# A change to a kernel

A Trainium2 kernel in Tile for eight cores. Each change is traced through the code before it is run; then its result is given, and at the end why.

## The inputs

From the reference program:

~~~python
D_MODEL = 1024
BATCH = 1
SEQ = 512
DEPTH = 2
HEAD_DIM = 64
SB_HEADS = 8
SB_WIDTH = SB_HEADS * HEAD_DIM
CONV_CH = 512
CONV_WIDTH = 3
ATT_HEADS = 16
KV_HEADS = 4
GQA_REP = ATT_HEADS // KV_HEADS
ATT_WIDTH = ATT_HEADS * HEAD_DIM
KV_WIDTH = KV_HEADS * HEAD_DIM
IDX_HEADS = 8
IDX_DIM = 64
TOPK_MAX = 256
REL_BUCKETS = 32
REL_MAX_DIST = 128
FFN_HIDDEN = ((-(-8 * D_MODEL // 3) + 255) // 256) * 256
QBLOCK = 128
EPS = 1e-6
N_EVEN = (DEPTH + 1) // 2
N_ODD = DEPTH // 2
EVEN_IN = 3 * SB_WIDTH + 3 * CONV_CH
ODD_IN = ATT_WIDTH + 2 * KV_WIDTH + IDX_HEADS * IDX_DIM + IDX_DIM + IDX_HEADS
kernel_name = "hybrid_stickbreak_shortconv_dsa_block"
_drawn_inputs = setup_float32
def setup_float32(seed: int = 0) -> dict:
    key = jax.random.key(0)
    ks = jax.random.split(key, 14)
    f32 = jnp.float32
    nrm = lambda k, shape, fan_in: jax.random.normal(k, shape, f32) * fan_in ** -0.5
    return {
        'x': jax.random.normal(ks[0], (BATCH, SEQ, D_MODEL), f32),
        'norm_mix': 1.0 + 0.01 * jax.random.normal(ks[1], (DEPTH, D_MODEL), f32),
        'norm_ffn': 1.0 + 0.01 * jax.random.normal(ks[2], (DEPTH, D_MODEL), f32),
        'ev_w_in': nrm(ks[3], (N_EVEN, D_MODEL, EVEN_IN), D_MODEL),
        'ev_conv_w': nrm(ks[4], (N_EVEN, CONV_WIDTH, CONV_CH), CONV_WIDTH),
        'ev_w_out': nrm(ks[5], (N_EVEN, SB_WIDTH + CONV_CH, D_MODEL), SB_WIDTH + CONV_CH),
        'od_w_in': nrm(ks[6], (N_ODD, D_MODEL, ODD_IN), D_MODEL),
        'od_q_gain': 1.0 + 0.01 * jax.random.normal(ks[7], (N_ODD, HEAD_DIM), f32),
        'od_k_gain': 1.0 + 0.01 * jax.random.normal(ks[8], (N_ODD, HEAD_DIM), f32),
        'od_w_out': nrm(ks[9], (N_ODD, ATT_WIDTH, D_MODEL), ATT_WIDTH),
        'rel_bias': 0.5 * jax.random.normal(ks[10], (REL_BUCKETS, ATT_HEADS), f32),
        'ffn_w_gate': nrm(ks[11], (DEPTH, D_MODEL, FFN_HIDDEN), D_MODEL),
        'ffn_w_up': nrm(ks[12], (DEPTH, D_MODEL, FFN_HIDDEN), D_MODEL),
        'ffn_w_down': nrm(ks[13], (DEPTH, FFN_HIDDEN, D_MODEL), FFN_HIDDEN),
    }
def setup_float32(seed=0):
    import zlib
    import numpy as np
    out = dict(_drawn_inputs(seed))
    spreads = {}
    factors = {'norm_mix': 3.191,
     'norm_ffn': 12.887,
     'od_q_gain': 48.44,
     'od_k_gain': 54.881,
     'rel_bias': 8.0}
    for name, (base, spread) in spreads.items():
        noise = np.random.default_rng([zlib.crc32(name.encode()), seed]).standard_normal(out[name].shape)
        drawn = base * np.exp(spread * noise) if base else spread * noise
        out[name] = __import__('jax').numpy.asarray(drawn.astype(out[name].dtype))
    for name, factor in factors.items():
        out[name] = (out[name] * factor).astype(out[name].dtype)
    return out
def setup_inputs():
    return {k: jnp.asarray(v).astype(jnp.bfloat16) for k, v in setup_float32(0).items()}
~~~

## The kernel

This version passes the check below. Parts that the changes do not touch are left out, as marked.

~~~python
import math
import numpy as np
import ml_dtypes
from contextlib import ExitStack
import concourse.bass as bass
from concourse import mybir
AF = mybir.ActivationFunctionType
ALU = mybir.AluOpType
AX = mybir.AxisListType
BF = mybir.dt.bfloat16
F16 = mybir.dt.float16
F32 = mybir.dt.float32
G = [list(range(8))]
CORE = ("core_a", "core_b", "hbm")
NEG = -1.0e30
EPS = 1e-6
ROUNDS = 7
# ... lines 18 to 31 left out
def _consts():
    i = np.arange(128)
    same = (i[:, None] % 64) == (i[None, :] % 64)
    block = ((i[:, None] // 64) == (i[None, :] // 64))
    ones = np.ones((128, 128))
    anti = ((i[:, None] // 16) == (i[None, :] // 16)) * ((i[:, None] % 16) + (i[None, :] % 16) == 15)
    pairT = np.zeros((128, 128))
    pairT[:64] = same[:64]
    tri = -8.0 * (i[:, None] >= i[None, :])
    cmask = np.where(i[:, None] < i[None, :], 0.0, NEG)
    pairn = same * np.where(i[None, :] < 64, 1.0, -1.0)
    sel = np.zeros((128, 4, 8, 16))
    for c in range(4):
        for f in range(16):
            sel[16 * c + f, c, :, f] = NEG
    cols = [tri, -8.0 * ones, cmask, ones, block, anti, pairT, same, pairn, sel.reshape(128, 512)]
    return np.concatenate(cols, 1).astype(ml_dtypes.bfloat16)
def _constsf():
    i = np.arange(128)
# ... lines 51 to 63 stand in the diff
    x = ins["x"]
    ident_d = nc.inline_tensor(np.eye(128).astype(ml_dtypes.bfloat16), name="ident_c")
    cst_d = nc.inline_tensor(_consts(), name="cst")
    cstf_d = nc.inline_tensor(_constsf(), name="cstf")
    q_i = np.arange(512)
    causal_d = nc.inline_tensor(np.where(q_i[None, :] <= q_i[:, None], 0.0, NEG).astype(ml_dtypes.bfloat16), name="causal")
    onehot = np.zeros((32, 512), np.float32)
    onehot[_bucket_of(511 - q_i), q_i] = 1.0
    onehot_d = nc.inline_tensor(onehot.astype(ml_dtypes.bfloat16), name="onehot")
    es = ExitStack()
    with es:
        W = es.enter_context(tc.sbuf_pool(name="w", bufs=1))
        A = es.enter_context(tc.sbuf_pool(name="a", bufs=1))
        P = es.enter_context(tc.psum_pool(name="p", bufs=1))
        D = es.enter_context(tc.tile_pool(name="d", bufs=1, space=bass.MemoryType.DRAM))
        pid = nc.sync.partition_id()
        def ps(tag, shape=None, dt=F32):
            return P.tile(shape or [128, 512], dt, name="ps_" + tag, tag=tag)
        def sb(name, shape, dt=BF, tag=None):
            return A.tile(shape, dt, name=name, tag=tag or name)
        pin = tc.keep_in_program_order
# ... lines 85 to 94 left out
        xn = [A.tile([128, 1024], BF, name=f"xn{i}", tag=f"og{i}") for i in range(4)]
        ident_t = W.tile([128, 128], BF, name="ident")
        nc.scalar.dma_start(out=ident_t[:], in_=ident_d[:, :])
        ident = ident_t[:]
        gsrc = W.tile([32, 128], BF, name="gsrc")
        nc.scalar.dma_start(out=gsrc[0:16, :], in_=ins["norm_mix"].rearrange("l (k p) -> (l k) p", p=128))
        nc.scalar.dma_start(out=gsrc[16:32, :], in_=ins["norm_ffn"].rearrange("l (k p) -> (l k) p", p=128))
        for t in range(4):
            nc.sync.dma_start(out=xn[t][:], in_=x[0, t * 128:(t + 1) * 128, :])
        w0 = W.tile([128, 8, 6, 64], BF, name="w0")
        win = ins["ev_w_in"]
        for slot, sec in ((0, 0), (1, 3), (2, 1), (3, 4), (5, 2), (4, 5)):
            nc.sync.dma_start(
                out=w0[:, :, slot, :],
                in_=win[0, :, bass.ds(pid * 64 + sec * 512, 64)].rearrange("(k p) c -> p k c", p=128))
        C = W.tile([128, 1664], BF, name="C")
        nc.sync.dma_start(out=C[:, 0:384], in_=cst_d[:, 0:384])
# ... lines 112 to 118 stand in the diff
        nc.sync.dma_start(out=C[:, 384:1664], in_=cst_d[:, 384:1664])
        wo0 = W.tile([128, 8, 1024], BF, name="wo0", tag="wo")
        for hf in range(2):
            for q4 in range(4):
                nc.sync.dma_start(out=wo0[hf * 64:(hf + 1) * 64, 2 * q4:2 * q4 + 2, :],
                                  in_=ins["ev_w_out"][0, hf * 512 + q4 * 128:hf * 512 + (q4 + 1) * 128, :].rearrange("(c p) n -> p c n", p=64))
        wg = W.tile([128, 8, 384], BF, name="wg")
        wu = W.tile([128, 8, 384], BF, name="wu")
        wd = W.tile([128, 3, 1024], BF, name="wd")
# ... lines 128 to 130 left out
        def load_up(l):
            for k in range(4):
                for t_, nm in ((wg, "ffn_w_gate"), (wu, "ffn_w_up")):
                    nc.sync.dma_start(out=t_[:, 2 * k:2 * k + 2, 0:352], in_=ins[nm][l, k * 256:(k + 1) * 256, :].rearrange("(k p) c -> p k c", p=128))
        def load_down(l):
            for k in range(2):
# ... lines 137 to 147 stand in the diff
        gate_d = D.tile([8, 64], BF, name="gate_d")
        def after(n, ap):
            g = nc.sync.dma_start(out=gate_d[n:n + 1, 0:16], in_=ap)
            return tc.issue_after(g.ins)
        epsb = W.tile([128, 1], F32, name="epsb")
        nc.vector.memset(epsb[:], EPS)
        warm = W.tile([128, 512], BF, name="warm")
        nc.vector.memset(warm[:], 0.0)
        def warmup(n, lhsT=None, rhs=None, tag="t1"):
# ... lines 157 to 163 stand in the diff
        xs = [A.tile([128, 1024], BF, name=f"xs{t}", tag=f"hall{t}") for t in range(4)]
        ptb = [ps("z%d" % k, [128, 2, 512], BF) for k in range(4)]
# ... lines 166 to 172 stand in the diff
            nc.scalar.activation(lnv[:, t:t + 1], ss[:, t:t + 1], AF.Ln, bias=epsb[:], scale=1.0 / 1024)
            nc.scalar.activation(rs[:, t:t + 1], lnv[:, t:t + 1], AF.Exp, scale=-0.5)
            nc.vector.tensor_scalar_mul(xs[t][:], xn[t][:], rs[:, t:t + 1])
            for kt in range(8):
                nc.tensor.transpose(ptb[kt // 2][:, kt % 2, t * 128:(t + 1) * 128], xs[t][:, kt * 128:(kt + 1) * 128], ident)
        tc.keep_in_program_order(nc.scalar.preload_act_table(AF.Softplus))
# ... lines 179 to 185 stand in the diff
                nc.scalar.activation(xT[:, kt, :], ptb[kt // 2][:, kt % 2, :], AF.Copy, scale=gT[:, kt:kt + 1])
            else:
                nc.vector.tensor_scalar_mul(xT[:, kt, :], ptb[kt // 2][:, kt % 2, :], gT[:, kt:kt + 1])
        pA, pB, pC = ps("b0"), ps("b1"), ps("t0")
        for pp, sl, pr in ((pA, slice(0, 2), slice(0, 128)), (pB, slice(2, 4), slice(0, 128))):
            for kt in range(8):
                nc.tensor.matmul(pp[pr, :], w0[:, kt, sl, :], xT[:, kt, :], start=kt == 0, stop=kt == 7)
# ... lines 193 to 213 stand in the diff
            for b2 in range(b, 4):
                off = (b2 - b) * 128
                nc.tensor.matmul(z[:, off:], tri if b2 == b else m8, spt[b2][:], start=False, stop=b2 == 3, skip_group_check=True)
        pV = ps("t1", [128, 4, 64])
        for t in range(4):
            for kt in range(8):
                nc.tensor.matmul(pV[:, t, :], xT[:, kt, t * 128:(t + 1) * 128], w0[:, kt, 5, :], start=kt == 0, stop=kt == 7)
        nc.vector.tensor_copy(vS0[:], pV[:])
        pO = ps("b0", [64, 512])
# ... lines 223 to 227 left out
        cat = A.tile([128, 512], BF, name="cat")
# ... lines 229 to 231 left out
        h_ = slice(64, 128)
        nc.vector.tensor_copy(cwf[h_], cw[h_])
        nc.vector.tensor_tensor(out=gg[h_], in0=BT[h_], in1=pC[h_, :], op=ALU.mult)
        nc.vector.tensor_scalar_mul(yy[h_], gg[h_], cwf[h_, 2:3])
        nc.vector.scalar_tensor_tensor(out=yy[h_, 1:512], in0=gg[h_, 0:511], scalar=cwf[h_, 1:2], in1=yy[h_, 1:512], op0=ALU.mult, op1=ALU.add)
        nc.vector.scalar_tensor_tensor(out=yy[h_, 2:512], in0=gg[h_, 0:510], scalar=cwf[h_, 0:1], in1=yy[h_, 2:512], op0=ALU.mult, op1=ALU.add)
        own = lambda ap: ap.rearrange("p (c s f) -> p c s f", c=4, s=8)
        cat4 = cat[:].rearrange("p (s c f) -> p c s f", s=8, c=4)
# ... lines 240 to 245 stand in the diff
        xoT = A.tile([128, 8, 64], BF, name="xoT")
        nc.vector.tensor_copy(xoT[:], pxo[:])
        catR = A.tile([128, 8, 64], BF, name="catR")
        coll(catR[:], cat[:].rearrange("p (s f) -> p s f", s=8), rearrange="R p S f -> S p R f")
        with after(0, catR[0:1, 0, 0:16]):
            load_down(0)
# ... lines 252 to 263 stand in the diff
                self.pn = ps("t1", [128, 64])
                self.xg = sb("xg", [128, 8, 64], F32)
                self.sq = sb("sq", [128, 8, 64], BF)
            def feed(self, xt, kts=(0, 8), rows=(0, 64)):
# ... lines 268 to 274 stand in the diff
                l_ = sb("nl", [128, 64], F32)
                self.r = sb("nr", [128, 64], F32)
                nc.scalar.activation(l_[:], self.pn[:], AF.Ln, bias=epsb[:], scale=1.0 / 1024)
                nc.scalar.activation(self.r[:], l_[:], AF.Exp, scale=-0.5)
            def apply(self, h, kts=(0, 8), rows=(0, 64)):
                (a, b), (c, d) = kts, rows
                nc.vector.tensor_tensor(out=h, in0=self.xg[:, a:b, c:d],
                                        in1=self.r[:, c:d].unsqueeze(1).to_broadcast([128, b - a, d - c]), op=ALU.mult)
        def out_proj(w_, a_, tags, xres, xout, nm):
            for hf in range(2):
                po = ps(tags[hf], [128, 4, 64])
                cs = (4 * hf, 4 * hf + 4)
                for ct in range(*cs):
                    for c in range(8):
                        nc.tensor.matmul(po[:, ct - cs[0], :], w_[:, c, ct * 128:(ct + 1) * 128], a_[:, c, :], start=c == 0, stop=c == 7)
                nc.vector.tensor_tensor(out=xout[:, cs[0]:cs[1], :], in0=po[:], in1=xres[:, cs[0]:cs[1], :], op=ALU.add)
                nm.feed(xout, kts=cs)
        x1 = A.tile([128, 8, 64], F32, name="x1")
        nm = Norm(16, "h0")
        out_proj(wo0, catR, ("b0", "b1"), xoT, x1, nm)
        RC = ((0, 16), (16, 32), (32, 48), (48, 64))
# ... lines 296 to 301 stand in the diff
                h = A.tile([128, 8, b - a], BF, name=f"hs{l}_{i}", tag=f"hs{i}")
                nm.apply(h[:], rows=(a, b))
                hs.append(h)
                halls.append(A.tile([128, 8, 8 * (b - a)], BF, name=f"hall{l}_{i}", tag=f"hall{i}"))
            with tc.collective(replica_groups=G, shared_outs=[t[:] for t in halls] + outs_, sems=NR + sems) as cc:
# ... lines 307 to 313 stand in the diff
                    a, b = RC[i]
                    n = b - a
                    pg = ps(("b0", "z0")[i % 2], [128, 3, 8 * n])
                    pu = ps(("b1", "z1")[i % 2], [128, 3, 8 * n])
                    for m in range(3):
                        for pp, w_ in ((pg, wg), (pu, wu)):
                            for kt in range(8):
                                pin(nc.tensor.matmul(pp[:, m, :], w_[:, kt, m * 128:(m + 1) * 128], halls[i][:, :, kt * n:(kt + 1) * n], start=kt == 0, stop=kt == 7))
                    sg = sb("sg%d" % (i % 2), [128, 3, 8 * n], F32)
                    nc.scalar.activation(sg[:], pg[:], AF.Silu)
                    hd = A.tile([128, 3, 8 * n], BF, name=f"hid{l}_{i}", tag=f"hid{i % 2}")
                    nc.vector.tensor_tensor(out=hd[:], in0=pu[:], in1=sg[:], op=ALU.mult)
                    hds[i] = hd
                front(0)
                for i in range(NR):
                    if i + 1 < NR:
                        front(i + 1)
                    back(cc, i, RC[i][0], RC[i][1], hds[i])
                    if i > 0:
                        fin(cc, i - 1)
                fin(cc, NR - 1)
# ... lines 335 to 364 stand in the diff
            for hf in range(2):
                pd = ps(("z2", "z3")[hf], [128, 4, 8 * n])
                for c in range(4):
                    ct = 4 * hf + c
                    for m in range(3):
                        pin(nc.tensor.matmul(pd[:, c, :], wd[:, m, ct * 128:(ct + 1) * 128], hd[:, m, :], start=m == 0, stop=m == 2))
                pdv = pd[:].rearrange("p c (s f) -> p s c f", s=8)
                if hf == 0:
                    nc.scalar.activation(part[:, :, 0:4, :], pdv, AF.Copy)
                else:
                    nc.vector.tensor_copy(part[:, :, 4:8, :], pdv)
# ... lines 376 to 398 stand in the diff
        pk = ps("z0", [128, 64])
        for kt in range(8):
            nc.tensor.matmul(pk[:], wid[:, kt, :, :], h1[:, kt, :], start=kt == 0, stop=kt == 7)
        kiT = A.tile([128, 64], BF, name="kiT")
        nc.scalar.activation(kiT[:], pk[:], AF.Copy)
        kiA = A.tile([128, 8, 64], BF, name="kiA")
        qi = A.tile([128, 4, 128], BF, name="qi")
        qb = A.tile([128, 8, 128], BF, name="qb")
        nc.gpsimd.memset(qi[:], 0.0)
        nc.gpsimd.memset(qb[:], 0.0)
        gq = W.tile([128, 2], F32, name="gq")
        nc.vector.tensor_scalar_mul(gq[:, 0:1], qkg[:, 0:1], 0.125)
        nc.vector.tensor_tensor(out=gq[:, 1:2], in0=gq[:, 0:1], in1=qkg[:, 1:2], op=ALU.mult)
        kA = A.tile([128, 8, 128], BF, name="kA", tag="xT")
        vD = D.tile([8, 64, 256], BF, name="vD")
        vS = A.tile([128, 4, 256], BF, name="vS")
        kn = A.tile([128, 128], BF, name="kn")
        vO = A.tile([64, 256], BF, name="vO")
# ... lines 417 to 432 stand in the diff
            nc.vector.tensor_scalar_mul(wsel[0:64, :], pwv[0:64, :, 0], sc_)
            nc.vector.tensor_scalar_mul(wsel[64:128, :], pwv[64:128, :, 1], sc_)
            dwt = A.tile([128, 4, 128], BF, name="dwt")
# ... lines 436 to 449 stand in the diff
                else:
# ... lines 451 to 469 stand in the diff
                pss = ps(ptag, [128, n])
                nc.tensor.matmul(pss[:], block, sq_[:, 0:n], start=True, stop=True)
                l_ = sb("hl", [128, 512], F32)
                r_ = sb("hr", [128, 512], F32)
                nc.scalar.activation(l_[:, 0:n], pss[:], AF.Ln, bias=epsb[:], scale=1.0 / 64)
                nc.scalar.activation(r_[:, 0:n], l_[:, 0:n], AF.Exp, scale=-0.5)
                return r_
            with tc.issue_after(last.ins):
                pkk = ps("t0", [128, 128])
                for g in range(2):
                    for kt in range(8):
# ... lines 481 to 483 left out
                pv = ps("z1", [64, 256])
# ... lines 485 to 491 left out
            with tc.issue_after(last.ins):
                pq = ps("b0", [128, 512])
                for j in range(8):
                    for h2 in range(2):
                        c0 = HEADS[j][h2] * 64
                        for kt in range(8):
                            nc.tensor.matmul(pq[h2 * 64:h2 * 64 + 64, j * 64:(j + 1) * 64], w1[:, kt, c0:c0 + 64], h1[:, kt, :], start=kt == 0, stop=kt == 7)
                r_ = head_rstd(pq, 512, "z2", None)
                qs = sb("qs", [128, 512], F32)
                nc.scalar.activation(qs[:], pq[:], AF.Copy)
                for h2 in range(2):
                    s = slice(h2 * 64, h2 * 64 + 64)
                    for gp in range(2):
                        v4 = lambda ap: ap[s, gp * 256:(gp + 1) * 256].rearrange("p (r c f) -> p c r f", r=4, c=4)
                        nc.gpsimd.tensor_tensor(out=qb[s, gp * 4:gp * 4 + 4, s].rearrange("p c (r f) -> p c r f", r=4), in0=v4(qs), in1=v4(r_), op=ALU.mult)
# ... lines 507 to 513 stand in the diff
                    nc.sync.dma_start(out=bias[16 * h:16 * h + 16, 4 * gp:4 * gp + 4, :], in_=ew[:, :, bass.ds(112 - pid * 16, 512)])
            wo1 = W.tile([128, 8, 1024], BF, name="wo1", tag="wo")
            for h2 in range(2):
                for q4 in range(2):
                    r0 = HEADS[4 * q4][h2] * 64
                    for q2 in range(2):
                        nc.sync.dma_start(out=wo1[h2 * 64:(h2 + 1) * 64, 4 * q4 + 2 * q2:4 * q4 + 2 * q2 + 2, :],
                                          in_=ins["od_w_out"][0, r0 + q2 * 128:r0 + (q2 + 1) * 128, :].rearrange("(c p) n -> p c n", p=64))
            load_up(1)
# ... lines 523 to 531 stand in the diff
        cnta = A.tile([128, ROUNDS], F32, name="cnta")
# ... lines 533 to 541 stand in the diff
                nc.scalar.activation(ja[:], psc2[:], AF.Sign, scale=-1.0, bias=thr[:, r, 1:2], accum_out=cnta[:, r:r + 1])
                nc.vector.tensor_scalar(out=jd[:], in0=psc[:], scalar1=thr[:, r, 0:1], scalar2=None, op0=ALU.is_ge, op1=ALU.add, accum_out=cntd[:, r:r + 1])
                pin(nc.vector.tensor_scalar(out=cnd[:, r, 0:1], in0=cntd[:, r:r + 1], scalar1=128.0, scalar2=None, op0=ALU.is_ge))
# ... lines 545 to 560 stand in the diff
            cu = sb("cu", [128, 512], F16)
            vv = sb("vv", [128, 512], BF, tag="catR")
            hi_ = A.tile([128, 1], F32, name="hi_")
            nlt = A.tile([128, 1], F32, name="nlt")
            need = A.tile([128, 1], F32, name="need")
            pin(nc.vector.tensor_tensor(out=hi_[:], in0=lo_, in1=stp(ROUNDS - 1), op=ALU.add))
            pin(nc.vector.tensor_scalar(out=ul[:], in0=psc[:], scalar1=lo_, scalar2=None, op0=ALU.is_lt, op1=ALU.add, accum_out=nlt[:]))
            nc.scalar.activation(us[:], psc2[:], AF.Sign, scale=-1.0, bias=hi_[:])
            nc.vector.scalar_tensor_tensor(out=ee[:], in0=us[:], scalar=0.0, in1=ul[:], op0=ALU.is_gt, op1=ALU.subtract)
            nc.vector.tensor_tensor_scan(out=cu[:], data0=ee[:], data1=warm[:], initial=0.0, op0=ALU.add, op1=ALU.add)
            nc.vector.tensor_scalar(out=need[:], in0=cu[:, 511:512], scalar1=nlt[:], scalar2=-384.0, op0=ALU.add, op1=ALU.add)
            nc.vector.scalar_tensor_tensor(out=vv[:], in0=cu[:], scalar=need[:], in1=ee[:], op0=ALU.is_gt, op1=ALU.mult)
        at = A.tile([128, 8, 64], BF, name="at")
# ... lines 574 to 580 stand in the diff
            for k, gp in enumerate(gps_):
                nc.tensor.matmul(pl[:, k, :], qb[:, 4 * gp + c, :], kA[:, :, gp * 64:(gp + 1) * 64].rearrange("p r (c f) -> p c r f", c=4)[:, 0:c + 1],
                                 start=True, stop=False, skip_group_check=True)
                pin(nc.tensor.matmul(pl[:, k, :], anti, bias[:, 4 * gp + 3 - c, 0:w], start=False, stop=c == 0, skip_group_check=True))
                for m in masks:
                    pin(nc.tensor.matmul(pl[:, k, :], sel[:, c, :], m[0:64, 0:w], start=False, stop=m is masks[-1], skip_group_check=True))
            return pl
# ... lines 588 to 651 stand in the diff
        recf = [A.tile([128, 8, 128], BF, name=f"recf{i}", tag=f"rec{i}") for i in range(NR)]
        outg = [A.tile([128, 8, 128], BF, name=f"outg{i}", tag=f"og{i}") for i in range(NR)]
        def more1(cc, halls):
            nc.vector.tensor_copy(x3b[:], x3[:])
            inc = cc.remote_dma_broadcast_einops(x3r[:], x3b[:], remote_sem=cc.sems[3 * NR], rearrange="R p S f -> S p R f")
            pin_pool()
            cc.wait_inc(cc.sems[3 * NR], inc, acquire=[x3r[:]])
            for i, (a, b) in enumerate(RC):
                nc.vector.tensor_copy(x3c[:, i, 0:8 * (b - a)].rearrange("p (r f) -> p r f", r=8), x3r[:, :, a:b])
        def back1(cc, i, a, b, hd):
# ... lines 662 to 664 left out
                pd = ps(("z2", "z3")[hf])
# ... lines 666 to 672 left out
            inc = cc.remote_dma_broadcast_einops(recf[i][0:n], part[0:n], remote_sem=cc.sems[NR + i], rearrange="R p S f -> S p R f")
            cc.wait_inc(cc.sems[NR + i], inc, acquire=[recf[i][0:n]])
            pin_pool()
        def fin1(cc, i):
            a, b = RC[i]
            n = 8 * (b - a)
            pf = ps(("t0", "t1")[i % 2], [128, 128])
# ... lines 680 to 684 left out
            inc = cc.remote_dma_broadcast_einops(outg[i][0:n], fo[0:n, :], remote_sem=cc.sems[2 * NR + i], repeat="R p f -> S p R f")
            cc.wait_inc(cc.sems[2 * NR + i], inc, acquire=[outg[i][0:n]])
# ... lines 687 to 689 left out
~~~

## The check

Each version is built for the chip and then run in the instruction-level simulator with its race detector on. The run must end, and the outputs must be finite and agree with the reference within bounds. A version can fail by a data race, a semaphore race, a deadlock, NaN or inf, wrong values, a read of memory that it has not written, or a refusal by the build. The simulator fills memory that was never written with NaN and refuses most reads of bytes that still belong to an earlier tile. Tile gives a tile its slot at its first write; tiles of one tag take their slots in the order in which the code first writes them, while other ready work may be reordered; a deadlock over slots is found when the kernel is built.

## Change 1, to the kernel above

~~~diff
--- before.py
+++ after.py
@@ -51,13 +51,14 @@
     same = ((i[:, None] % 64) == (i[None, :] % 64)).astype(float)
     lo = -same * (i[:, None] >= 64)
     half = (i // 64)[:, None]
-    off = np.zeros((128, ROUNDS, 2))
+    off = np.zeros((128, ROUNDS + 1, 2))
     st = np.zeros((128, ROUNDS))
     for r in range(ROUNDS):
-        off[:, r, 0] = (1 + 2 * half[:, 0]) * 5.0 ** -(r + 1)
-        off[:, r, 1] = (2 + 2 * half[:, 0]) * 5.0 ** -(r + 1)
-        st[:, r] = 5.0 ** -(r + 1)
-    return np.concatenate([same, lo, off.reshape(128, -1), st], 1).astype(np.float32)
+        st[:, r] = 1.01 * 5.0 ** -(r + 1)
+        off[:, r, 0] = (1 + 2 * half[:, 0]) * st[:, r]
+        off[:, r, 1] = (2 + 2 * half[:, 0]) * st[:, r]
+    dif = off[:, 1:] - off[:, :-1, 0:1]
+    return np.concatenate([same, lo, off[:, 0] - 0.005, dif.reshape(128, -1), st], 1).astype(np.float32)
 def kernel(tc, ins, outs):
     nc = tc.nc
     out = outs[0]
@@ -112,7 +113,6 @@
         tri, m8, cmask, ones, block, anti, pairT, same, pairn = (C[:, 128 * k:128 * (k + 1)] for k in range(9))
         sel = C[0:64, 1152:1664].rearrange("p (c m) -> p c m", c=4)
         cw = W.tile([128, 3], BF, name="cw")
-        nc.sync.dma_start(out=cw[64:128, :], in_=ins["ev_conv_w"][0].rearrange("t c -> c t"))
         xo = A.tile([64, 1024], BF, name="xo")
         for c in range(4):
             nc.sync.dma_start(out=xo[16 * c:16 * c + 16, :], in_=x[0, bass.ds(pid * 16 + 128 * c, 16), :])
@@ -137,11 +137,17 @@
                 nc.sync.dma_start(out=wd[:, k, :], in_=ins["ffn_w_down"][l, k * 128:(k + 1) * 128, :])
             nc.sync.dma_start(out=wd[0:96, 2, :], in_=ins["ffn_w_down"][l, 256:352, :])
         load_up(0)
-        cstf = W.tile([128, 256 + 3 * ROUNDS], F32, name="cstf")
+        cstf = W.tile([128, 258 + 3 * ROUNDS], F32, name="cstf")
         cm = W.tile([64, 512], BF, name="cm")
         qkg = W.tile([128, 2], BF, name="qkg")
         rb = W.tile([32, 16], BF, name="rb")
         oh = W.tile([32, 512], BF, name="oh")
+        nc.gpsimd.dma_start(out=cw[64:128, :], in_=ins["ev_conv_w"][0].rearrange("t c -> c t"))
+        nc.gpsimd.dma_start(out=rb[:], in_=ins["rel_bias"][:, :])
+        nc.gpsimd.dma_start(out=oh[:], in_=onehot_d[:, :])
+        for hf in range(2):
+            nc.gpsimd.dma_start(out=qkg[hf * 64:(hf + 1) * 64, 0:1], in_=ins["od_q_gain"].rearrange("o d -> d o"))
+            nc.gpsimd.dma_start(out=qkg[hf * 64:(hf + 1) * 64, 1:2], in_=ins["od_k_gain"].rearrange("o d -> d o"))
         w1v = ins["od_w_in"][0].rearrange("(k p) c -> p k c", p=128)
         w1 = W.tile([128, 8, 2120], BF, name="w1")
         wid = W.tile([128, 8, 2, 64], BF, name="wid")
@@ -157,7 +163,7 @@
             pw_ = ps(tag)
             for _ in range(n):
                 nc.tensor.matmul(pw_[:], lhsT if lhsT is not None else warm[:, 0:128], rhs if rhs is not None else warm[:], start=True, stop=True)
-        warmup(14)
+        warmup(10)
         ss = A.tile([128, 4], F32, name="ss")
         lnv = A.tile([128, 4], F32, name="lnv")
         rs = A.tile([128, 4], F32, name="rs")
@@ -166,7 +172,7 @@
         for t in range(4):
             junk = sb("junk%d" % (t % 2), [128, 1024], BF, tag=("hl", "hr")[t % 2])
             if t % 2 == 0:
-                nc.scalar.activation(junk[:], xn[t][:], AF.Square, accum_out=ss[:, t:t + 1])
+                pin(nc.scalar.activation(junk[:], xn[t][:], AF.Square, accum_out=ss[:, t:t + 1]))
             else:
                 nc.vector.scalar_tensor_tensor(out=junk[:], in0=xn[t][:], scalar=1.0, in1=xn[t][:],
                                                op0=ALU.mult, op1=ALU.mult, accum_out=ss[:, t:t + 1])
@@ -179,7 +185,7 @@
         gps = ps("t0", [128, 32], BF)
         nc.tensor.transpose(gps[:], gsrc[:], ident[0:32, 0:32])
         gT = W.tile([128, 32], F32, name="gT")
-        nc.vector.tensor_copy(gT[:], gps[:])
+        pin(nc.vector.tensor_copy(gT[:], gps[:]))
         xT = A.tile([128, 8, 512], BF, name="xT", tag="xT")
         for kt in range(8):
             if kt % 2 == 0:
@@ -193,21 +199,22 @@
         AT = A.tile([128, 512], BF, name="AT")
         BT = A.tile([128, 512], BF, name="BT")
         nc.scalar.activation(AT[:], pA[:], AF.Copy)
-        nc.vector.tensor_copy(BT[:, 0:256], pB[:, 0:256])
-        nc.scalar.activation(BT[:, 256:512], pB[:, 256:512], AF.Copy)
+        nc.vector.tensor_copy(BT[:], pB[:])
         vS0 = A.tile([128, 4, 64], BF, name="vS0")
         zt, spt = [], []
+        for kt in range(4):
+            pin(nc.tensor.matmul(pC[64:128, :], w0[:, kt, 4, :], xT[:, kt, :], start=kt == 0, stop=False))
         for b in range(4):
             n = 512 - 128 * b
             z = ps("z%d" % b, [128, n])
-            nc.tensor.matmul(z[:], BT[0:64, b * 128:(b + 1) * 128], AT[0:64, b * 128:512], start=True, stop=False, skip_group_check=True)
-            nc.tensor.matmul(z[:, 0:128], ident, cmask, start=False, stop=True, skip_group_check=True)
+            pin(nc.tensor.matmul(z[:], BT[0:64, b * 128:(b + 1) * 128], AT[0:64, b * 128:512], start=True, stop=False, skip_group_check=True))
+            pin(nc.tensor.matmul(z[:, 0:128], ident, cmask, start=False, stop=True, skip_group_check=True))
             s_ = sb("sp%d" % b, [128, n], F16)
             nc.scalar.activation(s_[:], z[:], AF.Softplus, scale=0.125)
             zt.append(z)
             spt.append(s_)
-        for kt in range(8):
-            nc.tensor.matmul(pC[64:128, :], w0[:, kt, 4, :], xT[:, kt, :], start=kt == 0, stop=kt == 7)
+        for kt in range(4, 8):
+            pin(nc.tensor.matmul(pC[64:128, :], w0[:, kt, 4, :], xT[:, kt, :], start=False, stop=kt == 7))
         tc.keep_in_program_order(nc.scalar.preload_act_table_set(LNEXP))
         for b in (3, 2, 1, 0):
             z = zt[b]
@@ -240,6 +247,12 @@
         nc.vector.tensor_tensor(out=cat4[h_], in0=own(AT[h_]), in1=own(yy[h_]), op=ALU.mult)
         nc.scalar.activation(cat4[0:64, 0:2], own(pO[:])[:, 0:2], AF.Copy)
         nc.vector.tensor_copy(cat4[0:64, 2:4], own(pO[:])[:, 2:4])
+        ebf = W.tile([16, 1024], BF, name="ebf")
+        eps_ = ps("t1", [16, 512])
+        nc.tensor.matmul(eps_[:], rb[:], oh[:], start=True, stop=True)
+        nc.vector.tensor_copy(ebf[:, 0:512], eps_[:])
+        nc.gpsimd.memset(ebf[:, 512:1024], NEG)
+        ed = D.tile([16, 1024], BF, name="ed")
         pxo = ps("t0", [128, 8, 64], BF)
         for kt in range(8):
             nc.tensor.transpose(pxo[:, kt, :], xo[:, kt * 128:(kt + 1) * 128], ident[0:64, 0:64])
@@ -252,12 +265,7 @@
             nc.sync.dma_start(out=cstf[:], in_=cstf_d[:, :])
             for c in range(4):
                 nc.sync.dma_start(out=cm[16 * c:16 * c + 16, :], in_=causal_d[bass.ds(pid * 16 + 128 * c, 16), :])
-            for hf in range(2):
-                nc.sync.dma_start(out=qkg[hf * 64:(hf + 1) * 64, 0:1], in_=ins["od_q_gain"].rearrange("o d -> d o"))
-                nc.sync.dma_start(out=qkg[hf * 64:(hf + 1) * 64, 1:2], in_=ins["od_k_gain"].rearrange("o d -> d o"))
-            nc.sync.dma_start(out=rb[:], in_=ins["rel_bias"][:, :])
-            nc.sync.dma_start(out=oh[:], in_=onehot_d[:, :])
-        warmup(8, lhsT=cat[:, 0:128], tag="t0")
+        warmup(5, lhsT=cat[:, 0:128], tag="t0")
         class Norm:
             def __init__(self, gcol, name):
                 self.gcol, self.name = gcol, name
@@ -268,7 +276,7 @@
                 (a, b), (c, d) = kts, rows
                 nc.scalar.activation(self.sq[:, a:b, c:d], xt[:, a:b, c:d], AF.Square)
                 for kt in range(a, b):
-                    nc.tensor.matmul(self.pn[:, c:d], ones, self.sq[:, kt, c:d], start=kt == 0, stop=kt == 7, skip_group_check=True)
+                    self.last = nc.tensor.matmul(self.pn[:, c:d], ones, self.sq[:, kt, c:d], start=kt == 0, stop=kt == 7, skip_group_check=True)
                 nc.vector.tensor_tensor(out=self.xg[:, a:b, c:d], in0=xt[:, a:b, c:d],
                                         in1=gT[:, self.gcol + a:self.gcol + b].unsqueeze(2).to_broadcast([128, b - a, d - c]), op=ALU.mult)
             def rstd(self):
@@ -296,6 +304,8 @@
         NR = len(RC)
         def ffn(l, nm, more, back, fin, sems, outs_):
             nm.rstd()
+            with tc.issue_after(nm.last.ins):
+                warmup(8, tag="t0")
             tc.keep_in_program_order(nc.scalar.preload_act_table(AF.Silu))
             hs, halls = [], []
             for i, (a, b) in enumerate(RC):
@@ -307,7 +317,7 @@
                 for i in range(NR):
                     inc = cc.remote_dma_broadcast_einops(halls[i][:], hs[i][:].rearrange("p k f -> p (k f)"), remote_sem=cc.sems[i], repeat="R p f -> S p R f")
                     cc.wait_inc(cc.sems[i], inc, acquire=[halls[i][:]])
-                warmup(6, lhsT=hs[0][:].rearrange("p k f -> p (k f)"), tag="t0")
+                warmup(3, lhsT=hs[0][:].rearrange("p k f -> p (k f)"), tag="t0")
                 more(cc, halls)
                 hds = {}
                 def front(i):
@@ -335,30 +345,14 @@
         x2 = A.tile([128, 8, 64], F32, name="x2")
         recs = [A.tile([128, 8, 8 * (b - a)], BF, name=f"rec0_{i}", tag=f"rec{i}") for i, (a, b) in enumerate(RC)]
         nm1 = []
-        eds = []
         def more0(cc, halls):
             with after(1, halls[NR - 1][0:1, 0, 0:16]):
                 for k in range(4):
                     nc.sync.dma_start(out=w1[:, 2 * k:2 * k + 2, 1536:2120], in_=w1v[:, 2 * k:2 * k + 2, 1536:2120])
-            ebf = W.tile([16, 1024], BF, name="ebf")
-            eps_ = ps("z2", [16, 512])
-            nc.tensor.matmul(eps_[:], rb[:], oh[:], start=True, stop=True)
-            nc.vector.tensor_copy(ebf[:, 0:512], eps_[:])
-            nc.vector.memset(ebf[:, 512:1024], NEG)
-            ed = D.tile([16, 1024], BF, name="ed")
-            nc.sync.dma_start(out=ed[:], in_=ebf[:])
-            eds.append(ed)
+                for d2 in range(2):
+                    nc.sync.dma_start(out=wid[:, :, d2, :], in_=w1v[:, :, 2048:2112])
+                nc.sync.dma_start(out=ed[:], in_=ebf[:])
         bias = W.tile([128, 8, 512], BF, name="bias")
-        def rest_w1(i):
-            with after(2 + i, recs[i][0:1, 0, 0:16]):
-                if i == 0:
-                    for d2 in range(2):
-                        nc.sync.dma_start(out=wid[:, :, d2, :], in_=w1v[:, :, 2048:2112])
-                    for k in range(2):
-                        nc.sync.dma_start(out=w1[:, 4 * k:4 * k + 4, 1024:1536], in_=w1v[:, 4 * k:4 * k + 4, 1024:1536])
-                else:
-                    for k in range(4 * i - 4, 4 * i):
-                        nc.sync.dma_start(out=w1[:, k, 0:1024], in_=w1v[:, k, 0:1024])
         def back0(cc, i, a, b, hd):
             n = b - a
             part = A.tile([128, 8, 8, n], BF, name=f"part0_{i}", tag=f"part{i}")
@@ -376,23 +370,34 @@
             inc = cc.remote_dma_broadcast_einops(recs[i][:], part[:].rearrange("p s c f -> p s (c f)"), remote_sem=cc.sems[NR + i], rearrange="R p S f -> S p R f")
             cc.wait_inc(cc.sems[NR + i], inc, acquire=[recs[i][:]])
             pin_pool()
-            if i < 3:
-                rest_w1(i)
+            if i == 0:
+                with after(2, recs[0][0:1, 0, 0:16]):
+                    for k in range(4):
+                        nc.sync.dma_start(out=w1[:, 2 * k:2 * k + 2, 1024:1536], in_=w1v[:, 2 * k:2 * k + 2, 1024:1536])
             if i == NR - 1:
                 tc.keep_in_program_order(nc.scalar.preload_act_table_set(LNEXP))
+        wps = None
         def fin0(cc, i):
+            nonlocal wps
             a, b = RC[i]
             n = b - a
             if not nm1:
                 nm1.append(Norm(8, "h1"))
             psum = ps("t0", [128, 8, n])
+            if i == NR - 2:
+                wps = ps("b0")
             for s in range(8):
                 pin(nc.tensor.matmul(psum[:], ident, recs[i][:, s, :], start=s == 0, stop=s == 7))
+            if i >= NR - 2:
+                for _ in range((4, 3)[i - NR + 2]):
+                    pin(nc.tensor.matmul(wps[:], warm[:, 0:128], warm[:], start=True, stop=True))
             nc.vector.tensor_tensor(out=x2[:, :, a:b], in0=psum[:], in1=x1[:, :, a:b], op=ALU.add)
             nm1[0].feed(x2, rows=(a, b))
         ffn(0, nm, more0, back0, fin0, NR, [t[:] for t in recs])
         nm = nm1[0]
         nm.rstd()
+        with tc.issue_after(nm.last.ins):
+            warmup(4, tag="b0")
         h1 = A.tile([128, 8, 64], BF, name="h1")
         for hf in range(2):
             nm.apply(h1[:, 4 * hf:4 * hf + 4, :], kts=(4 * hf, 4 * hf + 4))
@@ -417,16 +422,17 @@
         with tc.collective(replica_groups=G, shared_outs=[kiA[:], kA[:], vD[:]], sems=3) as cc:
             inc = cc.remote_dma_broadcast_einops(kiA[:], kiT[:], remote_sem=cc.sems[0], repeat="R p f -> S p R f")
             cc.wait_inc(cc.sems[0], inc, acquire=[kiA[:]])
-            pqi = ps("b0", [128, 4, 64])
-            for hp in range(4):
-                for kt in range(8):
-                    nc.tensor.matmul(pqi[:, hp, :], w1[:, kt, 1536 + hp * 128:1536 + (hp + 1) * 128], h1[:, kt, :], start=kt == 0, stop=kt == 7)
+            with after(3, kiA[0:1, 0, 0:16]):
+                for k in range(8):
+                    nc.sync.dma_start(out=w1[:, k, 0:1024], in_=w1v[:, k, 0:1024])
             pw = ps("z1", [128, 8])
             for h2 in range(2):
                 for kt in range(8):
                     nc.tensor.matmul(pw[h2 * 64:h2 * 64 + 64, :], h1[:, kt, :], w1[:, kt, 2112:2120], start=kt == 0, stop=kt == 7)
-            nc.scalar.activation(qi[0:64, :, 0:64], pqi[0:64], AF.Copy)
-            nc.vector.tensor_copy(qi[64:128, :, 64:128], pqi[64:128])
+            pqi = [ps("b0", [128, 2, 64]), ps("z2", [128, 2, 64])]
+            for hp in range(4):
+                for kt in range(8):
+                    nc.tensor.matmul(pqi[hp // 2][:, hp % 2, :], w1[:, kt, 1536 + hp * 128:1536 + (hp + 1) * 128], h1[:, kt, :], start=kt == 0, stop=kt == 7)
             wsel = A.tile([128, 4], F32, name="wsel")
             sc_ = 1.0 / math.sqrt(64 * 8)
             pwv = pw[:].rearrange("p (a b) -> p a b", b=2)
@@ -436,14 +442,18 @@
             dwn = A.tile([128, 4, 128], BF, name="dwn")
             for hp in range(4):
                 nc.vector.tensor_scalar_mul(dwn[:, hp, :], pairn, wsel[:, hp:hp + 1])
-            for hp in range(4):
-                nc.vector.tensor_scalar_mul(dwt[:, hp, :], same, wsel[:, hp:hp + 1])
-            psc = ps("b1", [128, 512])
+                nc.scalar.activation(dwt[:, hp, :], same, AF.Copy, scale=wsel[:, hp:hp + 1])
+            for s in (slice(0, 64), slice(64, 128)):
+                nc.scalar.activation(qi[s, 0:2, s], pqi[0][s], AF.Copy)
+                nc.vector.tensor_copy(qi[s, 2:4, s], pqi[1][s])
             psn = ps("t1", [128, 512])
+            psc, psc2 = ps("b1", [128, 512]), ps("z3", [128, 512])
+            for p_ in (psc, psc2):
+                nc.tensor.matmul(p_[:], pairT[0:64, :], cm[:], start=True, stop=False, skip_group_check=True)
             rls = []
             for hp in range(4):
-                pdt = ps("z%d" % hp)
-                dot = nc.tensor.matmul(pdt[:], qi[:, hp, :], kiA[:].rearrange("p r (c f) -> p c r f", c=4), start=True, stop=True)
+                pdt = ps(("z0", "z1", "z2", "t0")[hp])
+                pin(nc.tensor.matmul(pdt[:], qi[:, hp, :], kiA[:].rearrange("p r (c f) -> p c r f", c=4), start=True, stop=True))
                 rl = sb("rl%d" % hp, [128, 512], BF)
                 if hp % 2 == 0:
                     nc.scalar.activation(rl[:], pdt[:], AF.Relu)
@@ -451,19 +461,18 @@
                     nc.vector.tensor_scalar_max(rl[:], pdt[:], 0.0)
                 rls.append(rl)
             for hp in range(4):
-                nc.tensor.matmul(psn[:], dwn[:, hp, :], rls[hp][:], start=hp == 0, stop=hp == 3)
-            nc.tensor.matmul(psc[:], pairT[0:64, :], cm[:], start=True, stop=False)
-            for hp in range(4):
-                last = nc.tensor.matmul(psc[:], dwt[:, hp, :], rls[hp][:], start=False, stop=hp == 3)
+                pin(nc.tensor.matmul(psn[:], dwn[:, hp, :], rls[hp][:], start=hp == 0, stop=hp == 3))
             rmx = A.tile([128, 1], F32, name="rmx")
             nc.vector.reduce_max(out=rmx[:], in_=psn[:], axis=AX.X)
             prg = ps("t1", [128, 2])
-            nc.tensor.matmul(prg[:, 0:1], cstf[:, 0:128], rmx[:], start=True, stop=True)
-            pin(nc.tensor.matmul(prg[:, 1:2], cstf[:, 128:256], rmx[:], start=True, stop=True))
-            psc2 = ps("z3", [128, 512])
-            pin(nc.tensor.matmul(psc2[:], pairT[0:64, :], cm[:], start=True, stop=False))
             for hp in range(4):
-                last = nc.tensor.matmul(psc2[:], dwt[:, hp, :], rls[hp][:], start=False, stop=hp == 3)
+                if hp == 3:
+                    pin(nc.tensor.matmul(prg[:, 0:1], cstf[:, 0:128], rmx[:], start=True, stop=True))
+                    pin(nc.tensor.matmul(prg[:, 1:2], cstf[:, 128:256], rmx[:], start=True, stop=True))
+                pin(nc.tensor.matmul(psc[:], dwt[:, hp, :], rls[hp][:], start=False, stop=hp == 3, skip_group_check=True))
+            for hp in range(4):
+                last = nc.tensor.matmul(psc2[:], dwt[:, hp, :], rls[hp][:], start=False, stop=hp == 3, skip_group_check=True)
+                pin(last)
             def head_rstd(pp_, n, ptag, sq_eng):
                 sq_ = sb("hsq", [128, 512], BF)
                 nc.scalar.activation(sq_[:, 0:n], pp_[:], AF.Square)
@@ -507,7 +516,6 @@
         for r in range(8):
             vload = nc.sync.dma_start(out=vS[16 * r:16 * r + 16, :, :], in_=vD[r].rearrange("(c f) n -> f c n", c=4))
         with tc.issue_after(vload.ins):
-            ed = eds[0]
             for gp in range(2):
                 for h in range(8):
                     ew = bass.AP(ed[:].tensor, (gp * 8 + h) * 1024, [[1, 16], [128, 4], [1, 624]])
@@ -523,9 +531,9 @@
             load_down(1)
         rg = A.tile([128, 2], F32, name="rg")
         nc.vector.tensor_copy(rg[:], prg[:])
-        offs = A.tile([128, ROUNDS * 3], F32, name="offs")
-        nc.vector.tensor_scalar_mul(offs[:], cstf[:, 256:256 + 3 * ROUNDS], rg[:, 0:1])
-        base = A.tile([128, ROUNDS + 1], F32, name="base")
+        offs = A.tile([128, 2 + ROUNDS * 3], F32, name="offs")
+        nc.vector.tensor_scalar_mul(offs[:], cstf[:, 256:258 + 3 * ROUNDS], rg[:, 0:1])
+        base = A.tile([128, 1], F32, name="base")
         thr = A.tile([128, ROUNDS, 2], F32, name="thr")
         pre = A.tile([128, ROUNDS, 2], F32, name="pre")
         cntd = A.tile([128, ROUNDS], F32, name="cntd")
@@ -533,9 +541,8 @@
         cnd = A.tile([128, ROUNDS, 2], BF, name="cnd")
         jd = sb("jd", [128, 512], BF, tag="AT")
         ja = sb("ja", [128, 512], BF, tag="BT")
-        nc.vector.tensor_copy(base[:, 0:1], rg[:, 1:2])
-        nc.vector.tensor_scalar_add(thr[:, 0, :], offs[:, 0:2], base[:, 0:1])
-        stp = lambda r: offs[:, 2 * ROUNDS + r:2 * ROUNDS + r + 1]
+        nc.vector.tensor_scalar_add(thr[:, 0, :], offs[:, 0:2], rg[:, 1:2])
+        stp = lambda r: offs[:, 2 + 2 * ROUNDS + r:3 + 2 * ROUNDS + r]
         pnn = ps("t1", [128, ROUNDS])
         with tc.high_priority():
             for r in range(ROUNDS):
@@ -545,16 +552,14 @@
                 pin(nc.vector.tensor_scalar(out=cnd[:, r, 1:2], in0=cnta[:, r:r + 1], scalar1=256.0, scalar2=None, op0=ALU.is_le))
                 nc.tensor.matmul(pnn[:, r:r + 1], same, cnd[:, r, 0:1], start=True, stop=False, skip_group_check=True)
                 last = nc.tensor.matmul(pnn[:, r:r + 1], same, cnd[:, r, 1:2], start=False, stop=True, skip_group_check=True)
-                if r > 0:
-                    pin(nc.vector.scalar_tensor_tensor(out=base[:, r:r + 1], in0=pnn[:, r - 1:r], scalar=stp(r - 1), in1=base[:, r - 1:r], op0=ALU.mult, op1=ALU.add))
+                pin(nc.vector.tensor_scalar_add(pre[:, r, :], offs[:, 2 + 2 * r:4 + 2 * r], thr[:, r, 0:1]))
                 if r + 1 < ROUNDS:
-                    pin(nc.vector.tensor_scalar_add(pre[:, r, :], offs[:, 2 * r + 2:2 * r + 4], base[:, r:r + 1]))
                     pin(nc.vector.scalar_tensor_tensor(out=thr[:, r + 1, :], in0=pnn[:, r:r + 1].to_broadcast([128, 2]), scalar=stp(r), in1=pre[:, r, :], op0=ALU.mult, op1=ALU.add))
                 if r >= ROUNDS - 3:
                     with tc.issue_after(last.ins):
                         warmup(3, tag="z1")
-            nc.vector.scalar_tensor_tensor(out=base[:, ROUNDS:ROUNDS + 1], in0=pnn[:, ROUNDS - 1:ROUNDS], scalar=stp(ROUNDS - 1), in1=base[:, ROUNDS - 1:ROUNDS], op0=ALU.mult, op1=ALU.add)
-            lo_ = base[:, ROUNDS:ROUNDS + 1]
+            nc.vector.scalar_tensor_tensor(out=base[:], in0=pnn[:, ROUNDS - 1:ROUNDS], scalar=stp(ROUNDS - 1), in1=pre[:, ROUNDS - 1, 0:1], op0=ALU.mult, op1=ALU.add)
+            lo_ = base[:]
             ul = sb("ul", [128, 512], BF, tag="cat")
             us = sb("us", [128, 512], BF, tag="AT")
             ee = sb("ee", [128, 512], BF, tag="gg")
@@ -574,7 +579,7 @@
         nmx = A.tile([128, 8], F32, name="nmx")
         sm = A.tile([128, 8], F32, name="sm")
         rv = A.tile([128, 8], F32, name="rv")
-        prn, banks = {}, {}
+        prn = {}
         def logits(c, gps_, tag, masks=()):
             w = 128 * (c + 1)
             pl = ps(tag, [128, len(gps_), w])
@@ -588,64 +593,76 @@
         def mask(c, gps_, pl, m, last):
             for k, gp in enumerate(gps_):
                 nc.tensor.matmul(pl[:, k, :], sel[:, c, :], m[0:64, 0:128 * (c + 1)], start=False, stop=last, skip_group_check=True)
-        def soft(c, gps_, pl):
-            w, n, o = 128 * (c + 1), len(gps_), 2 * c + gps_[0]
-            nc.vector.reduce_max(out=nmx[:, o:o + n], in_=pl[:], axis=AX.X, negate=True)
-            for k, gp in enumerate(gps_):
-                q = o + k
-                pr = sb("pr%d" % (q % 2), [128, 512], BF)
-                nc.scalar.activation(pr[:, 0:w], pl[:, k, :], AF.Exp, bias=nmx[:, q:q + 1], accum_out=sm[:, q:q + 1])
-                nc.vector.reciprocal(rv[:, q:q + 1], sm[:, q:q + 1])
-                pn_ = A.tile([128, w], BF, name=f"pn{q}")
-                nc.vector.tensor_scalar_mul(pn_[:], pr[:, 0:w], rv[:, q:q + 1])
-                prn[q] = pn_
-        def apply_v(c, gp, tag, eng):
+        def r_max(c, gp, pl):
+            q = 2 * c + gp
+            return nc.vector.reduce_max(out=nmx[:, q:q + 1], in_=pl, axis=AX.X, negate=True)
+        def expo(c, gp, pl):
+            q, w = 2 * c + gp, 128 * (c + 1)
+            pr = A.tile([128, w], BF, name=f"pr{q}")
+            prs[q] = pr
+            return nc.scalar.activation(pr[:, 0:w], pl, AF.Exp, bias=nmx[:, q:q + 1], accum_out=sm[:, q:q + 1])
+        def norm_p(c, gp):
+            q, w = 2 * c + gp, 128 * (c + 1)
+            pin(nc.vector.reciprocal(rv[:, q:q + 1], sm[:, q:q + 1]))
+            pn_ = A.tile([128, w], BF, name=f"pn{q}")
+            prn[q] = pn_
+            pin(nc.vector.tensor_scalar_mul(pn_[:], prs[q][:, 0:w], rv[:, q:q + 1]))
+        def turn(c, gp):
             q, n = 2 * c + gp, c + 1
-            pT = ps(tag, [128, n, 128], BF)
+            pT = ps(("t1", "b1")[q % 2], [128, n, 128], BF)
             for kt in range(n):
-                nc.tensor.transpose(pT[:, kt, :], prn[q][:, kt * 128:(kt + 1) * 128], ident)
+                pin(nc.tensor.transpose(pT[:, kt, :], prn[q][:, kt * 128:(kt + 1) * 128], ident))
+            pts[q] = pT
+        def apply_v(c, gp):
+            q, n = 2 * c + gp, c + 1
             prT = A.tile([128, n, 128], BF, name=f"prT{q}", tag="prT%d" % (q % 3))
-            if eng:
-                nc.vector.tensor_copy(prT[:], pT[:])
+            if q % 2:
+                pin(nc.vector.tensor_copy(prT[:], pts[q][:]))
             else:
-                nc.scalar.activation(prT[:], pT[:], AF.Copy)
+                pin(nc.scalar.activation(prT[:], pts[q][:], AF.Copy))
             for h2 in range(2):
                 s = slice(h2 * 64, h2 * 64 + 64)
                 g = 2 * gp + h2
                 for kt in range(n):
-                    nc.tensor.matmul(pat[s, 4 * gp:4 * gp + 4, 16 * c:16 * c + 16], vS[:, kt, g * 64:(g + 1) * 64], prT[:, kt, s], start=kt == 0, stop=kt == n - 1, skip_group_check=True)
+                    pin(nc.tensor.matmul(pat[gp][s, :, 16 * c:16 * c + 16], vS[:, kt, g * 64:(g + 1) * 64], prT[:, kt, s], start=kt == 0, stop=kt == n - 1, skip_group_check=True))
+        prs, pts = {}, {}
         l0 = logits(0, (0, 1), "t0")
+        lg = {(0, gp): l0[:, gp, :] for gp in range(2)}
         l3 = [logits(3, (0,), "z0"), logits(3, (1,), "z1")]
         l2 = [logits(2, (0,), "z2"), None]
-        soft(0, (0, 1), l0)
+        for gp in range(2):
+            r_max(0, gp, lg[0, gp])
+            expo(0, gp, lg[0, gp])
         l2[1] = logits(2, (1,), "t0")
         pre_m = [(3, (0,), l3[0]), (3, (1,), l3[1]), (2, (0,), l2[0]), (2, (1,), l2[1])]
         for c, g_, pl in pre_m:
             mask(c, g_, pl, ul, False)
+            lg[c, g_[0]] = pl[:, 0, :]
         with tc.issue_after(last.ins):
             warmup(5, tag="b0")
-        pat = ps("b0", [128, 8, 64])
+        pat = [ps("b0", [128, 4, 64]), None]
         for c, g_, pl in pre_m:
             mask(c, g_, pl, vv, True)
         l1 = logits(1, (0, 1), "z3", (ul, vv))
-        soft(3, (0,), l3[0])
-        soft(3, (1,), l3[1])
-        apply_v(3, 0, "t1", 0)
-        soft(2, (0,), l2[0])
-        apply_v(3, 1, "b1", 1)
-        soft(2, (1,), l2[1])
-        apply_v(2, 0, "t1", 0)
-        soft(1, (0, 1), l1)
-        apply_v(2, 1, "b1", 0)
-        apply_v(0, 0, "t1", 1)
-        apply_v(0, 1, "b1", 1)
-        apply_v(1, 0, "t1", 0)
-        apply_v(1, 1, "b1", 1)
-        nc.scalar.activation(at[:, 0:4, :], pat[:, 0:4, :], AF.Copy)
-        nc.vector.tensor_copy(at[:, 4:8, :], pat[:, 4:8, :])
+        for gp in range(2):
+            lg[1, gp] = l1[:, gp, :]
+        order = [(3, 0), (3, 1), (2, 0), (2, 1), (1, 0), (1, 1), (0, 0), (0, 1)]
+        for k in range(len(order) + 2):
+            if k < 6:
+                pin(r_max(*order[k], lg[order[k]]))
+                pin(expo(*order[k], lg[order[k]]))
+            if k == 1:
+                pat[1] = ps("z0", [128, 4, 64])
+            if 1 <= k <= 8:
+                norm_p(*order[k - 1])
+                turn(*order[k - 1])
+            if k >= 2:
+                apply_v(*order[k - 2])
+        nc.scalar.activation(at[:, 0:4, :], pat[0][:], AF.Copy)
+        nc.vector.tensor_copy(at[:, 4:8, :], pat[1][:])
         x3 = A.tile([128, 8, 64], F32, name="x3")
         nm = Norm(24, "h2")
-        out_proj(wo1, at, ("z0", "z1"), x2, x3, nm)
+        out_proj(wo1, at, ("z1", "z2"), x2, x3, nm)
         x3b = A.tile([128, 8, 64], BF, name="x3b")
         x3r = A.tile([128, 8, 64], BF, name="x3r")
         x3c = A.tile([128, NR, 128], BF, name="x3c")
~~~

### Trace

1. Hunks in order.
- `_constsf`: `off` gains a round, `st` is scaled by 1.01, and differences `dif` are emitted. `cstf` and `offs` widen by 2, and `base` shrinks to one column.
- `cw`, `rb`, `oh`, `qkg` loads move to `nc.gpsimd.dma_start`. The bias-table product (`eps_`, `ebf`, `ed`) moves ahead of `pxo` and uses bank t1.
- Warmup counts change, and `Norm.last` is added. `pC` is split 4+4 around the z matmuls, and pins are added.
- `w1`/`wid` loads are regrouped, with gates 1, 2 and 3. `wps` (b0) is filled in `fin0`.
- Indexer: `pqi` becomes two tiles (b0, z2), `pdt[3]` moves to t0, and `psc`/`psc2` are opened early in b1/z3.
- The threshold recurrence is rewritten.
- Softmax is split into `r_max`, `expo`, `norm_p`, `turn`, `apply_v`. `pat` becomes b0 plus z0, and `out_proj` uses z1/z2.

2. Constants width. `same` 128 + `lo` 128 + `off[:, 0]` 2 + `dif` 7*2=14 + `st` 7 = 279. `cstf` is 258+21 = 279, so the full-tile DMA matches. `offs` is 23 wide: start 0:2, dif 2:16, st 16:23. `stp(6)` is 22:23, and `offs[:, 2 + 2 * r:4 + 2 * r]` at r=6 is 14:16. All are in bounds.

3. Does the recurrence equal the old one? Let base_r be the lower end, so thr_r = base_r + off_r. Then `pre` = thr_r[0] + off_{r+1} - off_r[0] = base_r + off_{r+1}. Adding n*st_r gives thr_{r+1}.
- At r=0, half 0: off is (1,2)st0, and both thresholds and base shift by the same -0.005 range.
- At r=3 the same identity holds, with dif at 8:10.
- At r=6, `off[:,7]` is zero, so `pre[:, 6, 0:1]` = base_6, and `base[:]` adds pnn*st6. This is the correct final lower end.
- Rows in half 1 start at 3st and subtract 3st, so they agree apart from fp32 rounding. That is far below the final step of about 1.3e-5 of the range.

4. Bracket coverage. The interval is [min - 0.005R, min + 1.005R], as five steps of 0.202R. A row with fewer than 128 causal keys never raises base. Its `hi_` then stays under min, so `ee` is zero on valid keys and all of them are kept. The margin would also absorb any rounding difference between `dwn` (VectorE) and `dwt` (now ScalarE). A ScalarE Copy with a [128,1] fp32 scale is an ordinary pointer operand.

5. Early loads. `cw`, `rb`, `oh` and `qkg` keep their shapes and dtypes, with no cast, DRAM to SBUF. The Trainium skill's "DMA: Bandwidth & Descriptors" gives GpSimd as the issuer of software-generated DMAs, and a plain copy is allowed there. Readers come later and are tracked on the same tiles: the `cwf` copy, the `eps_` matmul, and `gq`. Closed.

6. Bias table. `eps_` takes t1 after `pV`, whose only reader `tensor_copy(vS0[:], pV[:])` stands earlier. The next t1 tile is Norm's `pn`, written after `eps_` is copied out. `ebf` columns 0:512 come from VectorE and 512:1024 from the GpSimd memset, so `nc.sync.dma_start(out=ed[:], in_=ebf[:])` reads fully written bytes. `ed` is now a plain name, defined before `more0` and before the bias loads. `eds` and `rest_w1` vanish together with their printed uses.

7. `pC` split. kt 0 to 3 with start at 0, z matmuls to z0..z3, then kt 4 to 7 with start False. Could a z `start=True` clear `pC`'s bits? "PSUM — Partial Sum Buffer" in the Trainium skill limits the clear to the bank written, and `pC` is alone in t0. `gps`, the former t0 tile, is read by the `gT` copy before `pC`'s first write. All pins follow code order, as do the data edges.

8. `w1` coverage. Columns 1536:2120 and `wid` load in `more0`, 1024:1536 load at `back0` i=0, and 0:1024 load after `kiA` arrives. `pw`, `pqi` need the first, k/v the second, `pq` the third. Every column is written before use. Gate rows 0..3 lie inside `gate_d`'s 8. The sync queue waits for `kiA` only, whose broadcast depends on `kiT` and not on this load, so no cross-core cycle is printed.

9. `wps`. Trips: i=1 does front(2), using b0, and i=2 does front(3), using z0. i=3 runs back(3), then fin(2), which creates `wps` in b0 after front(2)'s silu has read it. fin(3) reuses it. `warmup(4, tag="b0")` then follows. `nonlocal` finds `wps = None` in `kernel`. `nm.last` is set in every `feed`, and all three norms are fed before `ffn` or the use.

10. Indexer banks, previous user to new user:
- b0: the b0 warmup, then `pqi[0]`, then `pq`.
- z2: `pd`, then `pqi[1]` (read by the `qi` copies), then `pdt[2]`.
- z1: `pw`, read by `wsel`, then `pdt[1]`.
- t0: the fin0 sum, then `pdt[3]`, then `pkk` after the max-with-zero copy.
- z3: `psc2` lives until the `us` Sign, and `l1` takes it later.

The two `qi` slices write exactly [0:64, :, 0:64] and [64:128, :, 64:128], as before. `prg` sits in t1 after `reduce_max` reads `psn`, and its starts do not touch b1, where `psc` is open. No cycle appears. Lines 481 to 483 and 485 to 491 are left out; whether they name `dot` or a conflicting bank cannot be seen.

11. Softmax pipeline. The q order is 6,7,4,5,2,3,0,1.
- k=0: max and exp of q6. k=1: max and exp of q7, `pat[1]` asks for z0, norm and turn of q6 into t1.
- k=2: q4 max/exp, turn q7 into b1, apply q6. k=3: turn q4 into t1, and its former tile was read at k=2.
- Last: k=8 turns q1 into b1 (q3's tile was read at k=7) and applies q0. k=9 applies q1.

Is z0 free for `pat[1]`? `l3[0]` is last read by `expo` at k=0, and `pat[1]` is first written by apply q7 at k=3. The t1 predecessor `pnn` and the b1 predecessor `psc` are last read before the loop.

12. `pr0`, `pr1` are written before the loop and read at k=7 and 8; each q has its own tile, so nothing overwrites them. `lg` has entries for all six pairs used. `prT` tags 0,1,1,2,2,0,0,1 are each consumed within the same call.

13. `pat[gp][s, :, 16c:16c+16]` is [64,4,16], 64 values against `prT[:, kt, s]`'s 64. Each group is finished under pins before another start in the same quadrants, so clearing bits loses nothing. c=0..3 fills all 64 columns before `at` reads them. z1 and z2 hold `l3[1]` and `l2[0]`, both consumed by then.

14. Space. `pr` grows from 2048 to 5120 bytes. The printed W tiles add up to about 95,488 bytes and the printed A tiles to about 108,928, total 204,416 against about 212,800. Left-out tiles such as `fo` remain uncounted; about 8.5 KB is left for them, so no overflow is shown.

15. Weighing. No printed line races, reads unwritten bytes or inverts a slot order, and the arithmetic identity holds. Residual risks are left-out lines using removed names, and SBUF space. The riskiest new access is `pat[1]` in z0, closed by the `expo` of (3,0) at k=0 preceding `pat[1]`'s first write at k=3. The forecast is that the version passes.

Verdict before the run: it passes the check (chance of passing: 80 in 100).

### Result

The version passed the check.

## Why change 1 passed

A near version deadlocked:

~~~text
concourse.bass_interp.DeadlockException: Deadlock detected!
Tile pr0_1548 (needed by I-1549, InstActivation from kernel.py::603) is waiting for a slot of tag 'pr0' (without tag= or offset=, a tile's tag is its name) of pool 'a' (bufs=1); all of that tag's slots are held by pr0_1500.
If the tiles on a line above must be live at the same time, raise bufs= for their tag or give some of them another tag.
Core 0, ins I-1559, InstActivation from kernel.py::622 deadlocked waiting for instruction I-1549, InstActivation from kernel.py::603 to start in instruction I-1559
[cut]
~~~

From that version to this one:

~~~diff
--- before.py
+++ after.py
@@ -599,5 +599,5 @@
         def expo(c, gp, pl):
             q, w = 2 * c + gp, 128 * (c + 1)
-            pr = sb("pr%d" % (q % 4), [128, 512], BF)
+            pr = A.tile([128, w], BF, name=f"pr{q}")
             prs[q] = pr
             return nc.scalar.activation(pr[:, 0:w], pl, AF.Exp, bias=nmx[:, q:q + 1], accum_out=sm[:, q:q + 1])
~~~

The softmax pipeline could most easily have broken on slots. `expo` for q=0 and q=1 runs before the loop, but their readers in `norm_p` run only at k=7 and k=8. Between them `expo` writes q=6, 7, 4, 5, 2, 3. The line `pr = A.tile([128, w], BF, name=f"pr{q}")` gives all eight tiles their own tag, so no later exponential waits for an early tile.

The near version used `"pr%d" % (q % 4)`, so q=4, written at k=2, shared tag `pr0` with q=0. Its exponential needs q=0's tile released, and that release needs `norm_p(0, 0)` at k=7. The pinned VectorE order puts this behind `norm_p(2, 0)` at k=3, which reads the q=4 exponential: a cycle.

The message says this: `pr0_1548` waits while `pr0_1500` holds the only slot (bufs=1). I-1559, an InstActivation stuck behind I-1549, is likely the pinned `prT` copy of q=6. q=5 against q=1 would close the same cycle (not run separately). q=6 then q=2, and q=7 then q=3, would not: those readers come before the next writer. The deciding rule, a tile waits until its tag's slot is released, comes from the message; the order comes from the code.

On a chip. No chip run of this version is shown, and a pass in the simulator leaves that open.

The trace in hindsight. Step 12 decided it: `pr0` and `pr1` are read at k=7 and k=8 and "each q has its own tile". It did not follow what sharing would cause.

Step 14 gives printed A tiles as "about 108,928". A recount from printed shapes, rounded to 32 bytes, gives about 107,872 (tag `prT2` holds at most 768 bytes), so the total is near 203,360 and about 9,500 bytes remain; harmless. No other number recounted differs.

Steps 10 and 14 rested partly on left-out lines; the pass settles slot order, removed names and space.

To carry over. When tiles are written before a software pipeline and read near its end, list writer and last reader per tag in pinned order, and check that no tag with one slot is rewritten in between.
